# A change to a kernel

A Trainium2 kernel in raw Bass. Each change is traced through the code before it is run; then its result is given, and at the end why.

## The inputs

From the reference program:

~~~python
D_MODEL = 1024
BATCH = 1
SEQ = 256
DEPTH = 2
CHUNK = 64
N_MIXERS = 2
N_LAYERS_A = (DEPTH + 1) // 2
N_LAYERS_B = DEPTH // 2
SGU_BLOCK = 128
SGU_WIDTH = 2 * D_MODEL
SGU_GROUPS = 16
SGU_GROUP_DIM = SGU_WIDTH // SGU_GROUPS
RWKV_HEAD_DIM = 64
RWKV_HEADS = D_MODEL // RWKV_HEAD_DIM
DECAY_LORA = 64
AAA_LORA = 64
MV_LORA = 32
GATE_LORA = 128
FFN_HIDDEN = 4 * D_MODEL
RMS_EPS = 1e-6
LN_EPS = 1e-5
GN_EPS = 64e-5
DEPTH_2 = 1
ATTN_HEADS = 8
HEAD_DIM = 64
ATTN_WIDTH = ATTN_HEADS * HEAD_DIM
Q_BLOCK = 128
POOL_WINDOWS = (2, 4, 8, 16)
POOL_GROUPS = len(POOL_WINDOWS)
POOL_WIDTH = D_MODEL - ATTN_WIDTH
POOL_GROUP_DIM = POOL_WIDTH // POOL_GROUPS
IN_WIDTH = 3 * ATTN_WIDTH + ATTN_HEADS + POOL_WIDTH
N_EXPERT_GROUPS = 4
EXPERTS_PER_GROUP = 8
TOP_K_EXPERT = 2
D_EXPERT = 256
N_MOD = 6
EPS = 1e-6
NEG_INF = -1e30
FGATE_BIAS_INIT = 3.0
_drawn_inputs = setup_inputs
def setup_inputs(seed=0):
    out = dict(first_inputs(seed))
    for name, value in second_inputs(seed + 1).items():
        if name != "x":
            out[name + "_2"] = value
    return out
def setup_inputs(seed=0):
    import zlib
    import numpy as np
    out = dict(_drawn_inputs(seed))
    spreads = {}
    factors = {'sgu_b_in': 4.034,
     'sgu_ln_g': 3.485,
     'sgu_ln_b': 6.029,
     'rwkv_w_lora_a': 8.0,
     'rwkv_w_lora_b': 8.0,
     'rwkv_a0': 3.892,
     'rwkv_k_k': 4.035,
     'rwkv_k_a': 3.482,
     'rwkv_ln_g': 4.721,
     'rwkv_ln_b': 7.67,
     'norm_mix_g_2': 8.0,
     'norm_ffn_g_2': 4.723,
     'norm_final_g_2': 8.534,
     'b_fgate_2': 37.508,
     'pool_scale_2': 2.828,
     'b_router_group_2': 8.0,
     'b_router_expert_2': 8.0}
    for name, (base, spread) in spreads.items():
        noise = np.random.default_rng([zlib.crc32(name.encode()), seed]).standard_normal(out[name].shape)
        drawn = base * np.exp(spread * noise) if base else spread * noise
        out[name] = __import__('jax').numpy.asarray(drawn.astype(out[name].dtype))
    for name, factor in factors.items():
        out[name] = (out[name] * factor).astype(out[name].dtype)
    return out
~~~

## The kernel

This version passes the check below. Parts that the changes do not touch are left out, as marked.

~~~python
from contextlib import ExitStack
import numpy as np
import concourse.bass as bass
from concourse import mybir
F32 = mybir.dt.float32
F32R = mybir.dt.float32r
ALU = mybir.AluOpType
ACT = mybir.ActivationFunctionType
AX = mybir.AxisListType
P = 128
SEQ, D = 256, 1024
TT = SEQ // P
KT = D // P
# ... lines 14 to 16 left out
HEADS, HD = 16, 64
CH = 64
NCH = SEQ // CH
AH = 8
AW = AH * HD
PG = 4
# ... lines 23 to 35 left out
AHEAD = 3
SLOT = 2048
STAGES = [("sgu_v", 8), ("sgu_u", 8), ("sgu_out", 8), ("ffn0", 32), ("rwkv_k", 4), ("rwkv_r", 4),
          ("rwkv_v", 4), ("rwkv_o", 4), ("ffn1", 32), ("in2", 8), ("out2", 4)]
FIRST, PIECES = {}, 0
for _name, _count in STAGES:
    FIRST[_name] = PIECES
# ... lines 43 to 53 left out
CST, NCST = {}, 0
for _name, _count in CONSTS:
    CST[_name] = NCST
# ... lines 57 to 77 left out
    half = np.arange(P)[:, None] // HD
# ... lines 79 to 84 left out
def pool_matrices():
    out = np.zeros((PG, SEQ, SEQ), np.float32)
# ... lines 87 to 91 left out
    return np.ascontiguousarray(out.reshape(PG, TT, P, SEQ).transpose(2, 1, 0, 3))
def attention_constants():
    t, s = np.arange(P)[:, None], np.arange(P)[None, :]
    diag = np.where(s <= t, 0.0, NEG)
# ... lines 96 to 108 stand in the diff
          "rwkv_g_lora_a", "rwkv_g_lora_b", "final_norm_g", "norm_final_g_2",
          "b_ada_2"]
def build(nc, a, out):
    with ExitStack() as ctx:
        sems = {}
        def sem(name):
            if name not in sems:
                sems[name] = ctx.enter_context(nc.semaphore(name))
            return sems[name]
# ... lines 118 to 127 left out
        X = sb("X", TT * D)
        arena_at = where[0]
        arena = sb("arena", 11 * SLOT + SLOT // 2)
        cst = sb("cst", NCST)
# ... lines 132 to 136 left out
        zeros, zero_cols = zeros_bf[:, :], zeros_bf[:, 0:1].to_broadcast([P, 512])
        assert where[0] <= nc.sbuf_usable_end, where[0]
        Xv = X[:, :].rearrange("p (t d) -> p t d", t=TT)
        def slot(i, n=1):
            return arena[:, i * SLOT:(i + n) * SLOT]
        def slot_r(name, i, cols, skip=0):
            return sb(name, cols, F32R, at=arena_at + 4 * (i * SLOT + skip))
        def tiles(ap, k=KT):
            return ap.rearrange("p (k t) -> p k t", k=k)
# ... lines 146 to 148 left out
        def colv(name, j):
            return col[:, COL[name] + j:COL[name] + j + 1]
        ident = cc("ident")
# ... lines 152 to 161 left out
        gst = small[:, 128:224]
# ... lines 163 to 166 left out
        HhT, HlT = tiles(Hh[:, :]), tiles(Hl[:, :])
# ... lines 168 to 196 left out
        MASKED = {"Arb": (r_Arb, "incl_upper", 8), "Aak": (r_Aak, "strict_upper", 16), "Ark": (r_Ark, "incl_upper", 16)}
        MATRIX_STEPS = [("M", 0, 0), ("B", 0, 2), ("M", 1, 6), ("B", 1, 0), ("K", 0, 4), ("K", 1, 0)]
# ... lines 199 to 202 left out
        NR = NG + EXPERTS
        W_SMALL = KT * AH + KT * NR + PG * P
        B_SMALL = AH + NR
        s_w = slot(1)[:, 0:W_SMALL]
        s_b = slot(1)[:, W_SMALL:W_SMALL + B_SMALL]
# ... lines 208 to 210 left out
        w_pool = s_w[:, KT * (AH + NR):].rearrange("p (g n) -> p g n", g=PG)
        causal = s_c[:, 0:3 * P]
        cum = s_c[:, 3 * P:3 * P + TT * SEQ].rearrange("p (t n) -> p t n", t=TT)
        f_cols = s_c[:, 3 * P + TT * SEQ:]
# ... lines 215 to 219 left out
        finrow_first, finrow = arena[:, 11 * SLOT:11 * SLOT + D], slot(10)[:, 0:D]
        scaled_x = tiles(slot(9), TT)
        rstd_first = scr[:, 80:82]
        ss_first, std_first, eps_first = scr[:, 82:84], scr[:, 84:86], scr[:, 86:88]
# ... lines 224 to 239 stand in the diff
        iota = small[:, 384:640]
        slots12 = scr[:, 0:4].rearrange("p (w t) -> p w t", w=2)
        wslot = scr[:, 128:132].rearrange("p (b n) -> p b n", b=2)
        G12 = slot(8)[:, 0:4 * QUAD].rearrange("p (w t n) -> p w t n", w=2, t=TT)
        Gw = [slot(8)[:, (4 + 2 * b) * QUAD:(6 + 2 * b) * QUAD] for b in range(2)]
        token_weight = [arena[:, 11 * SLOT + 204 + 2 * w:11 * SLOT + 206 + 2 * w] for w in range(2)]
        Grs = [slot_r(f"Gr{b}", 9, TT * QUAD, TT * QUAD * b) for b in range(2)]
        GrT = [tiles(g[:, :], TT) for g in Grs]
        scatter = [slot_r(f"scatter{b}", 9, TT * QUAD, TT * QUAD * (b + 2)) for b in range(2)]
        picked = [tiles(slot(4 + b)) for b in range(2)]
# ... lines 250 to 264 left out
        C2h, C2l = slot_r("C2h", 8, SLOT), slot_r("C2l", 9, SLOT)
        C2hT, C2lT = tiles(C2h[:, :]), tiles(C2l[:, :])
        ro = arena[:, 11 * SLOT:11 * SLOT + D]
        ps = ctx.enter_context(nc.psum_tensor("ps", [P, 8, 512], F32))
# ... lines 269 to 277 left out
        hi_done, lo_done, used = sem("hi_done"), sem("lo_done"), sem("pieces_done")
# ... lines 279 to 300 left out
        def _(sp):
            def load(n, src, i=None, k=KT, per=0):
                if i is not None:
                    sp.wait_ge(lo_done, i * per + (n - RING + 1))
                elif n >= RING:
                    sp.wait_ge(*low_of(n - RING))
                sp.dma_start(piece(raw, n, k), src).then_inc(raw_in[n % RING], 16)
            sp.dma_start(Xv[:, 0, :], a["x"][0][0:P, :]).then_inc(sem("x_in0"), 16)
            sp.dma_start(ident, a["consts"][:, CST["ident"]:CST["ident"] + P]).then_inc(sem("ident_in"), 16)
# ... lines 310 to 364 left out
                ada_loads(1, i)
            w = krows(a["w_in_2"][0])
            for c in range(8):
# ... lines 368 to 378 stand in the diff
            def pair_loads(v, b, gate_up_free, down_free):
                sp.wait_ge(sem("gate_up_mm"), gate_up_free)
                for j in range(2):
                    for s_ in range(2):
                        expert_part(j, b + s_, v[s_])
                sp.wait_ge(sem("down_mm"), down_free)
                for s_ in range(2):
                    expert_part(2, b + s_, v[s_])
            for b in range(4):
                for j in range(3):
# ... lines 389 to 391 left out
                    else:
                        sp.wait_ge(used, PIECES - RING + n % RING + 1)
# ... lines 394 to 411 left out
        def _(pool):
            def lo(n, i=None):
                pool.wait_ge(hi_done, n + 1 if i is None else i * RING + (n + 1))
                pool.tensor_tensor(wlo[n % RING][:, :], raw[n % RING][:, :],
                                   whi[n % RING][:, :].bitcast(F32), ALU.subtract).then_inc(lo_done, 1)
# ... lines 417 to 422 left out
            pool.wait_ge(used, FIRST["rwkv_o"])
            for ap, odd in ((r_X, 1), (r_Y, 0)):
                pool.tensor_copy(ap.rearrange("p t h (s two) -> p (t h) s two", two=2)[:, :, :, odd],
                                 cc("ident64").rearrange("p (s two) -> p s two", two=2)[:, :, odd].unsqueeze(1
                                 ).to_broadcast([P, TT * HEADS, CH // 2])).then_inc(sem("Q_zero"), 1)
            for lv in range(1, 5):
                pool.memset(r_Q[lv].rearrange("p t h s -> p (t h s)"), 0.0).then_inc(sem("Q_zero"), 1)
            for name in ("Arb", "Aak", "Ark"):
                dst, mask, copied = MASKED[name]
# ... lines 432 to 445 left out
        def _(act):
            def hi(n, i=0, per=0):
                if isinstance(i, int):
                    n += per * i
                    if n >= PIECES:
                        return
                    act.wait_ge(raw_in[n % RING], 16 * (n // RING + 1))
                    if n >= RING:
                        act.wait_ge(used, n - RING + 1)
                else:
                    act.wait_ge(raw_in[n % RING], i * (16 * per // RING) + 16 * (n // RING + 1))
                    act.wait_ge(used, i * per + (n - RING + 1))
                act.activation(whi[n % RING][:, :], raw[n % RING][:, :], ACT.Copy).then_inc(hi_done, 1)
# ... lines 459 to 462 left out
                        act.wait_ge(sem("zeros"), 1)
# ... lines 464 to 480 left out
            act.wait_ge(sem("zeros"), 1)
# ... lines 482 to 553 left out
            def rwkv():
# ... lines 555 to 617 left out
                for q in range(4):
                    act.activation(r_ktm[:, q // 2, by_heads(q), :], turned(4 + q).rearrange("p (h s) -> p h s", h=8),
                                   ACT.Copy).then_inc(sem("turned"), 1)
                for q in range(4):
                    act.activation(r_AU[:, q // 2, by_heads(q), 0, :], turned(8 + q).rearrange("p (h s) -> p h s", h=8),
                                   ACT.Copy).then_inc(sem("turned"), 1)
# ... lines 624 to 626 left out
                for q in range(4):
                    src = turned(16 + q).rearrange("p (f n) -> p f n", f=2)
# ... lines 629 to 631 left out
                for q in range(4):
                    act.activation(r_AU[:, q // 2, by_heads(q), 1, :], turned(20 + q).rearrange("p (h s) -> p h s", h=8),
                                   ACT.Copy).then_inc(sem("turned"), 1)
# ... lines 635 to 642 left out
                for b in range(4):
# ... lines 644 to 646 left out
                    act.activation(gst[:, 32 + 8 * b:40 + 8 * b], gst[:, 64 + 8 * b:72 + 8 * b], ACT.Sqrt, bias=gn_eps,
                                   scale=1.0 / HD).then_inc(sem("gn_std"), 1)
# ... lines 649 to 655 left out
            def gates_and_mixer():
# ... lines 657 to 661 left out
                for t in range(TT):
                    act.wait_ge(x_part, 4 * 3 + 2 * t + 2)
                    act.activation(tiles(slot(4), 2)[:, t, :], Xv[:, t, :], ACT.Square, scale=D ** -0.5,
                                   accum_out=ss_first[:, t:t + 1]).then_inc(sem("norm_ss"), 1)
# ... lines 666 to 668 left out
                for t in range(TT):
                    act.wait_ge(sem("scaled_x"), t + 1)
                    act.activation(tiles(slot(4), 2)[:, t, :], scaled_x[:, t, :], ACT.Square, scale=D ** -0.5,
                                   accum_out=ss[:, t:t + 1]).then_inc(sem("norm_ss"), 1)
                    act.wait_ge(sem("norm_ss"), TT * nth(4) + t - 1)
                    act.wait_ge(sem("eps_first"), t + 1)
                    act.activation(std[:, t:t + 1], ss[:, t:t + 1], ACT.Sqrt, bias=eps_first[:, t:t + 1]
                                   ).then_inc(sem("norm_std"), 1)
                act.wait_ge(sem("modcol"), 2)
# ... lines 678 to 709 stand in the diff
                gains(5, r_h, lambda j: gain2[:, 8 + j:9 + j], lambda j: modcol[:, 24 + j:25 + j])
                act.wait_ge(sem("norm_xn"), TT * 6)
                for t in range(TT):
                    act.activation(tiles(XhT[:, t, :]), by_rows(t), ACT.Copy, scale=rstd[:, t:t + 1]
                                   ).then_inc(sem("x_hi"), 1)
                act.dma_start(finrow, a["norm_final_g_2"].unsqueeze(0).to_broadcast([P, D])
                              ).then_inc(sem("fin_in"), 16)
                act.wait_ge(sem("ro_logits"), 1)
                act.activation(ro[:, 72:80], ro[:, 72:80], ACT.Exp).then_inc(sem("ro_exp"), 1)
                act.wait_ge(sem("ro_logits"), 2)
                act.activation(ro[:, 200:202], ro[:, 200:202], ACT.Exp).then_inc(sem("ro_exp"), 1)
# ... lines 721 to 729 left out
                def two_quads(i):
                    for q in range(2):
                        for pr in range(2):
# ... lines 733 to 740 left out
                            for half in range(2):
                                ins = act.activation(Yh[:, 512 * half:512 * (half + 1)], ps[:, 4 + half, :], ACT.Copy,
                                                     scale=wslot[:, q, pr:pr + 1])
# ... lines 744 to 759 left out
        def _(dve):
            chained = [0]
            chain = sem("dve_chain")
            def do(ins):
                chained[0] += 1
                ins.then_inc(chain, 1)
            def settle():
                dve.wait_ge(chain, chained[0])
# ... lines 768 to 789 left out
            dve.memset(zeros, 0.0).then_inc(sem("zeros"), 1)
# ... lines 791 to 933 left out
            def rwkv():
# ... lines 935 to 1021 left out
                            do(dve.tensor_tensor(r_M[:, t, g::2, :], src[g], wide(cc("strict_lower")), ALU.mult))
# ... lines 1023 to 1116 left out
                for b in range(4):
                    group = slice(8 * b, 8 * (b + 1))
                    dve.wait_ge(sem("y_sq"), b + 1)
                    dve.tensor_reduce(var[:, group], eight(r_sq, b), AX.X, ALU.add).then_inc(sem("gn_var"), 1)
# ... lines 1121 to 1125 left out
                def gated(q):
# ... lines 1127 to 1132 left out
                    dve.tensor_tensor(src, src, r_gT[:, 2 * q:2 * q + 2, :], ALU.mult).then_inc(sem("y_gated"), 1)
                def low(q):
                    dve.wait_ge(sem("y_hi"), q + 1)
                    dve.tensor_tensor(ClT[:, 2 * q:2 * q + 2, :], ps[:, 4 + q, :].rearrange("p (f n) -> p f n", f=2),
                                      ChT[:, 2 * q:2 * q + 2, :].bitcast(F32), ALU.subtract).then_inc(sem("rwkv_T"), 1)
# ... lines 1138 to 1160 left out
            def gated_add(m, done, before, last):
                tmp = tiles(slot(7 if m else 4), 4)
                for b in range(4):
                    if m == 0 and b < 3:
                        dve.wait_ge(acc_done, before + b + 1)
                    else:
                        dve.wait_ge(done, last if m == 0 else b + 1)
# ... lines 1168 to 1171 left out
            def mixer2():
# ... lines 1173 to 1180 left out
                do(dve.reciprocal(rstd_first, std_first))
                modulation(1)
                scales(4)
                for j in range(KT):
# ... lines 1185 to 1187 left out
                    settle()
                    dve.tensor_tensor(HlT[:, j, :], r_h[:, j, :], HhT[:, j, :].bitcast(F32), ALU.subtract
                                      ).then_inc(sem("norm_h"), 1)
# ... lines 1191 to 1272 stand in the diff
                scales(5)
                logits = ro[:, 0:72].rearrange("p (t n) -> p t n", t=TT)
                lg, le = logits[:, :, 0:NG], logits[:, :, NG:].rearrange("p t (g e) -> p t g e", g=NG)
# ... lines 1276 to 1300 left out
                dve.tensor_tensor(gexp, lg, spread(gmax, NG), ALU.subtract).then_inc(sem("ro_logits"), 1)
# ... lines 1302 to 1312 left out
                dve.tensor_tensor(e2, m2, m1, ALU.subtract).then_inc(sem("ro_logits"), 1)
# ... lines 1314 to 1451 left out
            def transposed_split(name, dh, dl):
                for q in range(4):
                    dve.wait_ge(sem(f"{name}_tp"), q + 1)
                    both = slice(2 * q, 2 * q + 2)
                    src = ps[:, 4 + q, :].rearrange("p (f t) -> p f t", f=2)
                    do(dve.tensor_copy(dh[:, both, :], src))
                    settle()
                    dve.tensor_tensor(dl[:, both, :], src, dh[:, both, :].bitcast(F32),
                                      ALU.subtract).then_inc(sem(f"{name}_T"), 1)
# ... lines 1461 to 1466 left out
        def _(pe):
# ... lines 1468 to 1471 left out
            def have(n, i=None, per=0):
                if i is None:
                    pe.wait_ge(*low_of(n))
                else:
                    pe.wait_ge(lo_done, i * per + (n + 1))
                return n
            def feature_tiles(n, bank, xh, xl, wait_k=None):
                wh, wl = piece(whi, n, KT), piece(wlo, n, KT)
                for f in range(2):
                    for k in range(KT):
                        if wait_k and f == 0:
                            wait_k(k)
                        c = slice(P * f, P * (f + 1))
# ... lines 1485 to 1493 stand in the diff
                        c = slice(P * t, P * (t + 1))
# ... lines 1495 to 1503 stand in the diff
                            w = slice(512 * half, 512 * (half + 1))
                            ins = mm3(ps[:, 2 * t + half, :], xh[:, k, c], xl[:, k, c], wh[:, k, w], wl[:, k, w],
                                      first and k == 0, last and k == 1)
                        if 2 * t + half == 3:
                            ins.then_inc(used, 1)
                        elif mark:
                            ins.then_inc(acc_done, 1)
# ... lines 1511 to 1523 left out
            pe.wait_ge(sem("zeros"), 1)
            h_ready = norm(0)
            for c in range(8):
# ... lines 1527 to 1529 left out
                token_tiles(n, 2 * (c // 2 % 2), HhT, HlT, c % 2, h_ready if c < 2 else None).then_inc(used, 1)
            for c in range(8):
# ... lines 1532 to 1534 left out
                feature_tiles(n, 4 + c % 4, HhT, HlT).then_inc(used, 1)
# ... lines 1536 to 1887 left out
            def mixer2():
# ... lines 1889 to 1897 left out
                h_ready = norm(4)
                def f_gate():
                    pe.wait_ge(sem("small_in"), 48)
                    pe.wait_ge(sem("gates_done"), 1)
                    for t in range(TT):
                        for k in range(KT):
# ... lines 1904 to 1982 stand in the diff
                for t in range(TT):
                    for k in range(KT):
# ... lines 1985 to 1989 left out
                for t in range(TT):
                    for s_ in range(TT):
# ... lines 1992 to 2013 left out
                def scatter_add(buf, pair, finish=False):
                    for t in range(TT):
                        w = scatter[buf][:, SEQ * pair + P * t:SEQ * pair + P * (t + 1)]
                        for half in range(2):
                            h = slice(512 * half, 512 * (half + 1))
                            pe.matmul(ps[:, 2 * t + half, :], w, Yh[:, h], start=False, stop=False,
                                      skip_group_check=True)
                            pe.matmul(ps[:, 2 * t + half, :], w, Yl[:, h], start=False, stop=False,
                                      skip_group_check=True)
                            if finish:
                                pe.matmul(ps[:, 2 * t + half, :], zeros, zero_cols, start=False, stop=True,
                                          skip_group_check=True).then_inc(sem("moe_done"), 1)
# ... lines 2026 to 2092 left out
    def columns(v):
        return np.asarray(v, np.float32).reshape(-1, P).T
# ... lines 2095 to 2130 left out
~~~

## The check

Each version is built for the chip and then run in the instruction-level simulator with its race detector on. The run must end, and the outputs must be finite and agree with the reference within bounds. A version can fail by a data race, a semaphore race, a deadlock, NaN or inf, wrong values, a read of memory that it has not written, or a refusal by the build. The simulator fills memory that was never written with NaN and refuses most reads of bytes that still belong to an earlier tile. The race detector takes semaphore waits and drains, with what follows from them, as order. Queue order serves between TensorE's matmuls and transposes, except in the row-tile case below; on another engine it does not order a compute instruction's write after an earlier compute instruction's read, whatever the distance. It also counts as data races, when nothing orders them, two engines on one PSUM bank and 32-partition quadrant, reads included; two matmuls from different row tiles of one tiling mode into one bank and quadrant; and two Pool instructions in which different Q7 cores both read or both write the same 16 partitions, the cores being counted from each operand's start partition. A wait on an engine's compute instruction covers its earlier compute instructions. Most reads of SBUF or PSUM bytes last written under another tensor's name are refused, padding included.

## Change 1, to the kernel above

~~~diff
--- before.py
+++ after.py
@@ -96,13 +96,17 @@
     mask = np.concatenate([diag, np.zeros((P, P)), diag], 1)
     cum = (np.arange(SEQ)[:, None] <= np.arange(SEQ)[None, :]) * 1.0
     cum = cum.reshape(TT, P, SEQ).transpose(1, 0, 2).reshape(P, TT * SEQ)
-    rows = np.zeros((P, 2 + AH))
-    rows[AH:2 * AH, 0] = 1.0
-    rows[0:AH, 1] = 1.0
-    for h in range(AH):
-        rows[h, 2 + h] = rows[AH + h, 2 + h] = 1.0
+    rows = np.zeros((P, 2 + AH // 2))
+    for odd in range(2):
+        base = HD * odd
+        rows[base + AH:base + 2 * AH, 0] = 1.0
+        rows[base:base + AH, 1] = 1.0
+        for j in range(AH // 2):
+            h = 2 * j + odd
+            rows[base + h, 2 + j] = rows[base + AH + h, 2 + j] = 1.0
     return np.concatenate([mask, cum, rows], 1).astype(np.float32)
-ATTC = 3 * P + TT * SEQ + 2 + AH
+ATTC = 3 * P + TT * SEQ + 2 + AH // 2
+FR = HD + 2 * AH
 DIRECT = ["x", "ffn_w1", "ffn_w2", "sgu_w_in", "sgu_b_in", "sgu_b_s", "sgu_w_out", "rwkv_w_rkv",
           "rwkv_w_o", "w_ada_2", "w_in_2", "w_out_2", "w_expert_gate_2", "w_expert_up_2",
           "w_expert_down_2", "rwkv_w_lora_a", "rwkv_w_lora_b", "rwkv_a_lora_a", "rwkv_a_lora_b",
@@ -224,16 +228,23 @@
         qT, kT = tiles(slot(5)[:, 0:1024], 4), tiles(slot(5)[:, 1024:2048], 4)
         vtm, utm = tiles(slot(6)[:, 0:1024], TT), tiles(slot(6)[:, 1024:2048], TT)
         poolm = slot(7).rearrange("p (t g n) -> p t g n", t=TT, g=PG)
-        lf2 = arena[:, 11 * SLOT:11 * SLOT + 64].rearrange("p (t n) -> p t n", t=TT)
-        f_tmp = arena[:, 11 * SLOT + 64:11 * SLOT + 128]
-        f_a = arena[0:2 * AH, 11 * SLOT + 128:11 * SLOT + 384]
-        f_b = arena[0:2 * AH, 11 * SLOT + 384:11 * SLOT + 640]
-        f_bh = tiles(slot(4), AH)[0:2 * AH]
-        prob = slot(2)[:, 0:6 * P].rearrange("p (b n) -> p b n", b=2)
-        probT = slot(3)[:, 0:6 * P].rearrange("p (b n) -> p b n", b=2)
-        pdiff = slot(2)[:, 1024:1536].rearrange("p (b n) -> p b n", b=2)
-        pmix = slot(3)[:, 1024:1536].rearrange("p (b n) -> p b n", b=2)
-        att_stat = gst[:, 0:8].rearrange("p (b n) -> p b n", b=2)
+        f_at = 11 * SLOT
+        lf2 = arena[:, f_at:f_at + TT * 2 * FR].rearrange("p (t n) -> p t n", t=TT)
+        f_tmp = arena[:, f_at + 320:f_at + 336]
+        f_a = arena[0:FR, f_at + 384:f_at + 640]
+        f_b = arena[0:FR, f_at + 640:f_at + 896]
+        f_bh = tiles(slot(4)[:, 0:4 * SEQ], 4)[0:FR]
+        prob_at = CST["strict_lower"]
+        def prob(h):
+            if h // 2 % 2 == 0:
+                return slot(8)[:, 384 * (h % 2):384 * (h % 2 + 1)]
+            return cst[:, prob_at + 384 * (h % 2):prob_at + 384 * (h % 2 + 1)]
+        def probT(h):
+            place, n = (slot(0), h) if h < 5 else (slot(9), h - 5) if h < 7 else (slot(4)[:, 1024:SLOT], 0)
+            return place[:, 384 * n:384 * (n + 1)]
+        pdiff = slot(4)[:, 1408:1920].rearrange("p (b n) -> p b n", b=2)
+        att_max, att_sum = gst[:, 0:2 * AH], gst[:, 2 * AH:4 * AH].rearrange("p (t h) -> p t h", t=TT)
+        att_out = tiles(slot(5)[:, 0:1024], TT)
         moe_index = nc.alloc_sbuf_tensor_at("moe_index", [P, EXTRA + 1], mybir.dt.int32, offset=where[0])
         where[0] += 64
         assert where[0] <= nc.sbuf_usable_end, where[0]
@@ -368,11 +379,12 @@
                 if c < 4:
                     load(FIRST["in2"] + c, w[:, :, 256 * c:256 * (c + 1)])
                 else:
-                    at = 512 * (c // 2) + (AH if c >= 6 else 0)
+                    at = 3 * 512 + AH if c < 6 else 2 * 512
                     load(FIRST["in2"] + c, w[:, 4 * (c % 2):4 * (c % 2) + 4, at:at + 512], k=4)
             w = krows(a["w_out_2"][0])
             for c in range(4):
-                load(FIRST["out2"] + c, w[:, 2 * c:2 * c + 2, :], k=2)
+                k = (2 * c + KT // 2) % KT
+                load(FIRST["out2"] + c, w[:, k:k + 2, :], k=2)
             def expert_part(j, b, v):
                 sp.dma_start(w_e[b][j][:, :].rearrange("p (o n) -> p o n", o=1), w_expert[j][:, bass.ds(v, 1), :]
                              ).then_inc(sem(f"w_in{b // 2}{j}"), 16)
@@ -678,32 +690,55 @@
                 gains(4, HhT, lambda j: gain2[:, j:j + 1], lambda j: modcol[:, j:j + 1])
                 act.wait_ge(sem("gate_mm"), 9)
                 act.dma_start(slot(7), a["pool_matrices"]).then_inc(sem("pool_in"), 16)
-                for c in range(8):
-                    act.wait_ge(used, FIRST["in2"] + c + 1)
-                    if c < 4:
-                        act.activation((qT if c < 2 else kT)[:, 2 * (c % 2):2 * (c % 2) + 2, :],
-                                       ps[:, 4 + c, :].rearrange("p (f n) -> p f n", f=2), ACT.Copy,
-                                       scale=HD ** -0.5 if c < 2 else 1.0).then_inc(sem("in2_copied"), 1)
-                    elif c % 2:
-                        for t in range(TT):
-                            act.activation((vtm if c < 6 else utm)[:, t, :], ps[:, c - 1 + t, :], ACT.Copy
-                                           ).then_inc(sem("in2_copied"), 1)
-                    hi(FIRST["in2"] + c + AHEAD)
-                    if c == 3:
-                        fl = f_tmp[:, 16:32].rearrange("p (t n) -> p t n", t=TT)
+                IN, OUT = FIRST["in2"], FIRST["out2"]
+                fl = f_tmp.rearrange("p (t n) -> p t n", t=TT)
+                for c in range(4):
+                    act.wait_ge(used, IN + c + 1)
+                    act.activation((qT if c < 2 else kT)[:, 2 * (c % 2):2 * (c % 2) + 2, :],
+                                   ps[:, 4 + c, :].rearrange("p (f n) -> p f n", f=2), ACT.Copy,
+                                   scale=HD ** -0.5 if c < 2 else 1.0).then_inc(sem("in2_copied"), 1)
+                    hi(IN + c + AHEAD)
+                    if c == 0:
                         act.wait_ge(sem("f_negabs"), 1)
                         act.activation(fl, fl, ACT.Exp).then_inc(sem("f_ln"), 1)
                         act.wait_ge(sem("f_ln"), 1)
                         act.activation(fl, fl, ACT.Ln, bias=1.0).then_inc(sem("f_ln"), 1)
-                for h in range(AH):
-                    st = att_stat[:, h % 2, :]
-                    act.wait_ge(sem("att_max"), h + 1)
-                    p_ = prob[:, h % 2, :]
-                    act.activation(p_[:, 0:P], p_[:, 0:P], ACT.Exp, bias=st[:, 0:1], accum_out=st[:, 2:3])
-                    act.activation(p_[:, P:3 * P], p_[:, P:3 * P], ACT.Exp, bias=st[:, 1:2],
-                                   accum_out=st[:, 3:4]).then_inc(sem("att_exp"), 1)
-                for c in range(4):
-                    hi(FIRST["out2"] + c + AHEAD)
+                def exponentials(p):
+                    for h in (2 * p, 2 * p + 1):
+                        act.wait_ge(sem("att_max"), h + 1)
+                        for t, at in ((0, slice(0, P)), (1, slice(P, 3 * P))):
+                            ins = act.activation(prob(h)[:, at], ps[:, 2 * (p % 2) + h % 2, at], ACT.Exp,
+                                                 bias=att_max[:, 2 * h + t:2 * h + t + 1],
+                                                 accum_out=att_sum[:, t, h:h + 1])
+                        ins.then_inc(sem("att_exp"), 1)
+                def token_copies(dst, first):
+                    for t in range(TT):
+                        act.activation(dst[:, t, :], ps[:, first + t, :], ACT.Copy).then_inc(sem("in2_copied"), 1)
+                def pool_high(g):
+                    act.wait_ge(sem("pmix_mm"), g + 1)
+                    act.activation(C2hT[:, 4 + g, :], ps[:, 6 + g % 2, SEQ:2 * SEQ], ACT.Copy, scale=colv("pool_scale", g)
+                                   ).then_inc(sem("c2_hi"), 1)
+                exponentials(0)
+                hi(IN + 7)
+                exponentials(1)
+                act.wait_ge(used, IN + 6)
+                token_copies(utm, 6)
+                exponentials(2)
+                hi(OUT)
+                exponentials(3)
+                hi(OUT + 1)
+                pool_high(0)
+                pool_high(1)
+                act.wait_ge(used, IN + 8)
+                token_copies(vtm, 4)
+                pool_high(2)
+                pool_high(3)
+                hi(OUT + 2)
+                hi(OUT + 3)
+                for j in range(4):
+                    act.wait_ge(sem("att_tp"), j // 2 + 1)
+                    act.activation(C2hT[:, j, :], ps[:, 6 + j // 2, SEQ * (j % 2):SEQ * (j % 2 + 1)], ACT.Copy
+                                   ).then_inc(sem("c2_hi"), 1)
             def moe():
                 act.dma_start(iota, a["iota"]).then_inc(sem("iota_in"), 16)
                 squares(5, 5)
@@ -1191,82 +1226,91 @@
                 gate_rows()
                 for t in range(TT):
                     do(dve.tensor_scalar(Xv[:, t, :], scaled_x[:, t, :], rstd_first[:, t:t + 1], None, ALU.mult))
-                z = f_tmp[:, 0:16].rearrange("p (t n) -> p t n", t=TT)
-                e = f_tmp[:, 16:32].rearrange("p (t n) -> p t n", t=TT)
+                z = ps[:, 3, 0:16].rearrange("p (t n) -> p t n", t=TT)
+                e = f_tmp.rearrange("p (t n) -> p t n", t=TT)
                 dve.wait_ge(sem("small_in"), 48)
+                do(dve.memset(lf2, 0.0))
                 dve.wait_ge(sem("f_mm"), 1)
-                do(dve.memset(lf2, 0.0))
-                do(dve.tensor_tensor(z, ps[:, 3, 0:16].rearrange("p (t n) -> p t n", t=TT),
-                                     s_b[:, 0:AH].unsqueeze(1).to_broadcast([P, TT, AH]), ALU.add))
-                settle()
-                do(dve.tensor_scalar(e, z, -1.0, None, ALU.mult))
-                settle()
-                dve.tensor_tensor(e, e, z, ALU.min).then_inc(sem("f_negabs"), 1)
+                do(dve.tensor_tensor(z, z, s_b[:, 0:AH].unsqueeze(1).to_broadcast([P, TT, AH]), ALU.add))
+                settle()
+                dve.scalar_tensor_tensor(e, z, -1.0, z, ALU.mult, ALU.min).then_inc(sem("f_negabs"), 1)
+                dve.wait_ge(sem("f_negabs"), 1)
                 do(dve.tensor_scalar(z, z, 0.0, None, ALU.min))
                 settle()
                 dve.wait_ge(sem("f_ln"), 2)
-                do(dve.tensor_tensor(lf2[:, :, 0:AH], z, e, ALU.subtract))
-                dve.tensor_tensor(lf2[:, :, 24:32], e, z, ALU.subtract).then_inc(sem("f_log"), 1)
+                for odd in range(2):
+                    at = HD * odd
+                    do(dve.tensor_tensor(lf2[:, :, at:at + AH], z, e, ALU.subtract))
+                    at = FR + HD * odd + AH
+                    ins = dve.scalar_tensor_tensor(lf2[:, :, at:at + AH], z, -1.0, e, ALU.mult, ALU.add)
+                    if odd == 0:
+                        do(ins)
+                settle()
+                ins.then_inc(sem("f_log"), 1)
                 dve.wait_ge(sem("F_mm"), 1)
-                do(dve.tensor_scalar(f_a, ps[0:16, 3, 0:SEQ], f_cols[0:16, 0:1], None, ALU.add))
-                do(dve.tensor_scalar(f_b, ps[0:16, 2, 0:SEQ], f_cols[0:16, 1:2], None, ALU.add))
-                settle()
-                for h in range(AH):
-                    ins = dve.tensor_scalar(f_bh[:, h, :], f_b, f_cols[0:16, 2 + h:3 + h], None, ALU.mult)
+                do(dve.tensor_scalar(f_a, ps[0:FR, 3, 0:SEQ], f_cols[0:FR, 0:1], None, ALU.add))
+                do(dve.tensor_scalar(f_b, ps[0:FR, 2, 0:SEQ], f_cols[0:FR, 1:2], None, ALU.add))
+                settle()
+                for j in range(AH // 2):
+                    ins = dve.tensor_scalar(f_bh[:, j, :], f_b, f_cols[0:FR, 2 + j:3 + j], None, ALU.mult)
                 ins.then_inc(sem("f_log"), 1)
-                for g in range(PG):
+                def maxima(p):
+                    for h in (2 * p, 2 * p + 1):
+                        score = ps[:, 2 * (p % 2) + h % 2, 0:3 * P]
+                        dve.wait_ge(sem("score_mm"), p + 1)
+                        do(dve.tensor_tensor(score, score, causal, ALU.add))
+                        settle()
+                        do(dve.tensor_reduce(att_max[:, 2 * h:2 * h + 1], score[:, 0:P], AX.X, ALU.max, negate=True))
+                        settle()
+                        dve.tensor_reduce(att_max[:, 2 * h + 1:2 * h + 2], score[:, P:3 * P], AX.X, ALU.max, negate=True
+                                          ).then_inc(sem("att_max"), 1)
+                def transposed(p):
+                    dve.wait_ge(sem("probT_mm"), p + 1)
+                    for h in (2 * p, 2 * p + 1):
+                        ins = dve.tensor_copy(probT(h), ps[:, 2 * (p % 2) + h % 2, 0:3 * P])
+                        if h % 2 == 0:
+                            do(ins)
+                    ins.then_inc(sem("probT"), 1)
+                def difference(g):
                     dve.wait_ge(sem("pool_mm"), g + 1)
                     if g >= 2:
                         dve.wait_ge(sem("pmix_mm"), g - 1)
-                    dve.tensor_copy(pdiff[:, g % 2, :], ps[:, 4 + g % 2, 0:SEQ]).then_inc(sem("pdiff"), 1)
-                    dve.wait_ge(sem("pmix_mm"), g + 1)
-                    do(dve.tensor_scalar(pmix[:, g % 2, :], ps[:, 6 + g % 2, 0:SEQ], colv("pool_scale", g), None,
-                                         ALU.mult))
-                    settle()
-                    do(dve.tensor_copy(C2hT[:, 4 + g, :], pmix[:, g % 2, :]))
-                    settle()
-                    dve.tensor_tensor(C2lT[:, 4 + g, :], pmix[:, g % 2, :], C2hT[:, 4 + g, :].bitcast(F32),
-                                      ALU.subtract).then_inc(sem("pool_done"), 1)
-                def softmax_in(h):
-                    p_, st = prob[:, h % 2, :], att_stat[:, h % 2, :]
-                    dve.wait_ge(sem("score_mm"), h + 1)
-                    if h >= 2:
-                        dve.wait_ge(sem("probT_mm"), h - 1)
-                    do(dve.tensor_tensor(p_, ps[:, h % 2, 0:3 * P], causal, ALU.add))
-                    settle()
-                    do(dve.tensor_tensor(p_, ps[:, 2 + h % 2, 0:3 * P], p_, ALU.add))
-                    settle()
-                    do(dve.tensor_reduce(st[:, 0:1], p_[:, 0:P], AX.X, ALU.max, negate=True))
-                    dve.tensor_reduce(st[:, 1:2], p_[:, P:3 * P], AX.X, ALU.max, negate=True
-                                      ).then_inc(sem("att_max"), 1)
-                def softmax_scale(h):
-                    p_, st = prob[:, h % 2, :], att_stat[:, h % 2, :]
-                    dve.wait_ge(sem("att_exp"), h + 1)
-                    do(dve.reciprocal(st[:, 2:4], st[:, 2:4]))
-                    settle()
-                    do(dve.tensor_scalar(p_[:, 0:P], p_[:, 0:P], st[:, 2:3], None, ALU.mult))
-                    dve.tensor_scalar(p_[:, P:3 * P], p_[:, P:3 * P], st[:, 3:4], None, ALU.mult
-                                      ).then_inc(sem("prob"), 1)
-                def softmax_out(h):
-                    dve.wait_ge(sem("probT_mm"), h + 1)
-                    if h >= 2:
-                        dve.wait_ge(sem("av_mm"), h - 1)
-                    dve.tensor_copy(probT[:, h % 2, :], ps[:, 4 + h % 2, 0:3 * P]).then_inc(sem("probT"), 1)
-                    if h % 2:
-                        dve.wait_ge(sem("av_mm"), h + 1)
-                        j = h // 2
-                        src = ps[:, 6 + j % 2, 0:SEQ]
-                        do(dve.tensor_copy(C2hT[:, j, :], src))
-                        settle()
-                        dve.tensor_tensor(C2lT[:, j, :], src, C2hT[:, j, :].bitcast(F32),
-                                          ALU.subtract).then_inc(sem("att_done"), 1)
-                dve.wait_ge(sem("pool_done"), PG)
-                softmax_in(0)
-                for h in range(AH):
-                    softmax_scale(h)
-                    if h + 1 < AH:
-                        softmax_in(h + 1)
-                    softmax_out(h)
+                    dve.tensor_copy(pdiff[:, g % 2, :], ps[:, 6 + g % 2, 0:SEQ]).then_inc(sem("pdiff"), 1)
+                def pool_low(g):
+                    dve.wait_ge(sem("c2_hi"), g + 1)
+                    dve.scalar_tensor_tensor(C2lT[:, 4 + g, :], ps[:, 6 + g % 2, SEQ:2 * SEQ], colv("pool_scale", g),
+                                             C2hT[:, 4 + g, :].bitcast(F32), ALU.mult, ALU.subtract
+                                             ).then_inc(sem("c2_lo"), 1)
+                settle()
+                maxima(0)
+                maxima(1)
+                transposed(0)
+                maxima(2)
+                transposed(1)
+                maxima(3)
+                transposed(2)
+                difference(0)
+                difference(1)
+                transposed(3)
+                pool_low(0)
+                pool_low(1)
+                difference(2)
+                difference(3)
+                pool_low(2)
+                pool_low(3)
+                dve.wait_ge(sem("att_exp"), AH)
+                do(dve.reciprocal(att_sum, att_sum))
+                settle()
+                for t in range(TT):
+                    dve.wait_ge(sem("av_mm"), t + 1)
+                    dve.tensor_tensor(att_out[:, t, :].rearrange("p (h s) -> p h s", h=AH),
+                                      ps[:, 4 + t, :].rearrange("p (h s) -> p h s", h=AH),
+                                      att_sum[:, t, :].unsqueeze(2).to_broadcast([P, AH, HD]), ALU.mult
+                                      ).then_inc(sem("att_scaled"), 1)
+                for j in range(4):
+                    dve.wait_ge(sem("c2_hi"), 4 + j + 1)
+                    dve.tensor_tensor(C2lT[:, j, :], ps[:, 6 + j // 2, SEQ * (j % 2):SEQ * (j % 2 + 1)],
+                                      C2hT[:, j, :].bitcast(F32), ALU.subtract).then_inc(sem("c2_lo"), 1)
                 settle()
                 gated_add(0, used, ACC_BEFORE["out2"], PIECES)
             def moe():
@@ -1485,9 +1529,9 @@
                         ins = mm3(ps[:, bank, 256 * f:256 * (f + 1)], wh[:, k, c], wl[:, k, c],
                                   xh[:, k, :], xl[:, k, :], k == 0, k == KT - 1)
                 return ins
-            def token_tiles(n, bank, xh, xl, half, wait_k=None):
+            def token_tiles(n, bank, xh, xl, half, wait_k=None, ts=range(TT)):
                 wh, wl = piece(whi, n, 4), piece(wlo, n, 4)
-                for t in range(TT):
+                for t in ts:
                     for k in range(4):
                         if wait_k and t == 0:
                             wait_k(4 * half + k)
@@ -1495,9 +1539,9 @@
                         ins = mm3(ps[:, bank + t, :], xh[:, 4 * half + k, c], xl[:, 4 * half + k, c],
                                   wh[:, k, :], wl[:, k, :], half == 0 and k == 0, half == 1 and k == 3)
                 return ins
-            def accumulate(n, xh, xl, first, last, mark=False):
+            def accumulate(n, xh, xl, first, last, mark=False, ts=range(TT)):
                 wh, wl = piece(whi, n, 2), piece(wlo, n, 2)
-                for t in range(TT):
+                for t in ts:
                     for half in range(2):
                         for k in range(2):
                             c = slice(P * t, P * (t + 1))
@@ -1904,79 +1948,122 @@
                             ins = pe.matmul(ps[:, 3, AH * t:AH * (t + 1)], r_h[:, k, P * t:P * (t + 1)], w_f[:, k, :],
                                             start=k == 0, stop=k == KT - 1)
                     ins.then_inc(sem("f_mm"), 1)
-                for c in range(8):
-                    n = have(FIRST["in2"] + c)
-                    if c < 4:
-                        feature_tiles(n, 4 + c, HhT, HlT, h_ready if c == 0 else None).then_inc(used, 1)
-                    else:
-                        pe.wait_ge(sem("in2_copied"), 2 * (c // 2) - 2)
-                        token_tiles(n, 4 + 2 * (c // 2 % 2), HhT, HlT, c % 2).then_inc(used, 1)
-                    if c == 0:
-                        f_gate()
-                    if c == 5:
-                        pe.wait_ge(sem("f_log"), 1)
-                        for b, at in ((3, 0), (2, 16)):
-                            for t in range(TT):
-                                ins = pe.matmul(ps[0:16, b, 0:SEQ], lf2[:, t, at:at + 16], cum[:, t, :],
-                                                start=t == 0, stop=t == TT - 1)
-                        ins.then_inc(sem("F_mm"), 1)
-                pe.wait_ge(sem("in2_copied"), 8)
-                pe.wait_ge(sem("pool_in"), 16)
+                def scores(p):
+                    if p >= 2:
+                        pe.wait_ge(sem("probT"), p - 1)
+                    pe.wait_ge(sem("in2_copied"), 3 if p < 2 else 4)
+                    blocks = ((slice(0, P), 0, P), (slice(P, 3 * P), 1, SEQ))
+                    for o, t, s_ in blocks:
+                        tok = slice(P * t, P * (t + 1))
+                        for odd in range(2):
+                            f = slice(HD * odd, HD * (odd + 1))
+                            pe.matmul(ps[:, 2 * (p % 2) + odd, o], qT[f, p, tok], kT[f, p, 0:s_], start=o.start == 0,
+                                      stop=False, skip_group_check=True)
+                    for o, t, s_ in blocks:
+                        tok = slice(P * t, P * (t + 1))
+                        for odd in range(2):
+                            f = slice(HD * odd, HD * odd + 2 * AH)
+                            ins = pe.matmul(ps[:, 2 * (p % 2) + odd, o], f_a[f, tok], f_bh[f, p, 0:s_], start=False,
+                                            stop=True, skip_group_check=True)
+                    ins.then_inc(sem("score_mm"), 1)
+                def prob_transposes(p):
+                    pe.wait_ge(sem("att_exp"), 2 * p + 2)
+                    for h in (2 * p, 2 * p + 1):
+                        for b in range(3):
+                            ins = pe.transpose(ps[:, 2 * (p % 2) + h % 2, P * b:P * (b + 1)], prob(h)[:, P * b:P * (b + 1)],
+                                               ident)
+                    ins.then_inc(sem("probT_mm"), 1)
                 def pool_mean(g):
+                    if g >= 2:
+                        pe.wait_ge(sem("c2_lo"), g - 1)
                     for t in range(TT):
-                        ins = pe.matmul(ps[:, 4 + g % 2, 0:SEQ], utm[:, t, P * g:P * (g + 1)], poolm[:, t, g, :],
+                        ins = pe.matmul(ps[:, 6 + g % 2, 0:SEQ], utm[:, t, P * g:P * (g + 1)], poolm[:, t, g, :],
                                         start=t == 0, stop=t == TT - 1)
                     ins.then_inc(sem("pool_mm"), 1)
                 def pool_mix(g):
                     pe.wait_ge(sem("pdiff"), g + 1)
-                    pe.matmul(ps[:, 6 + g % 2, 0:SEQ], w_pool[:, g, :], pdiff[:, g % 2, :],
+                    pe.matmul(ps[:, 6 + g % 2, SEQ:2 * SEQ], w_pool[:, g, :], pdiff[:, g % 2, :],
                               start=True, stop=True).then_inc(sem("pmix_mm"), 1)
+                def weighted_values():
+                    pe.wait_ge(sem("in2_copied"), 8)
+                    pe.wait_ge(sem("probT"), 4)
+                    for t in range(TT):
+                        for h in range(AH):
+                            o = ps[:, 4 + t, HD * h:HD * (h + 1)]
+                            for b in range(t + 1):
+                                ins = pe.matmul(o, probT(h)[:, P * (t + b):P * (t + b + 1)], vtm[:, b, HD * h:HD * (h + 1)],
+                                                start=b == 0, stop=b == t)
+                        ins.then_inc(sem("av_mm"), 1)
+                def out_transposes():
+                    for t in range(TT):
+                        pe.wait_ge(sem("att_scaled"), t + 1)
+                        if t == 0:
+                            pe.wait_ge(sem("c2_lo"), 4)
+                        for j in range(4):
+                            ins = pe.transpose(ps[:, 6 + j // 2, SEQ * (j % 2) + P * t:SEQ * (j % 2) + P * (t + 1)],
+                                               att_out[:, t, P * j:P * (j + 1)], ident)
+                            if t == TT - 1 and j % 2:
+                                ins.then_inc(sem("att_tp"), 1)
+                for c in range(4):
+                    n = have(FIRST["in2"] + c)
+                    feature_tiles(n, 4 + c, HhT, HlT, h_ready if c == 0 else None).then_inc(used, 1)
+                    if c == 0:
+                        f_gate()
+                    if c == 2:
+                        pe.wait_ge(sem("f_log"), 1)
+                        for b, at in ((3, 0), (2, FR)):
+                            for t in range(TT):
+                                ins = pe.matmul(ps[0:FR, b, 0:SEQ], lf2[:, t, at:at + FR], cum[:, t, :],
+                                                start=t == 0, stop=t == TT - 1)
+                        ins.then_inc(sem("F_mm"), 1)
+                def columns(c, t):
+                    n = have(FIRST["in2"] + c)
+                    ins = token_tiles(n, 6 if c < 6 else 4, HhT, HlT, c % 2, None, (t,))
+                    if t == 1:
+                        ins.then_inc(used, 1)
+                pe.wait_ge(sem("f_log"), 2)
+                scores(0)
+                pe.wait_ge(sem("in2_copied"), 4)
+                columns(4, 0)
+                scores(1)
+                columns(4, 1)
+                prob_transposes(0)
+                columns(5, 0)
+                scores(2)
+                columns(5, 1)
+                prob_transposes(1)
+                columns(6, 0)
+                scores(3)
+                columns(6, 1)
+                prob_transposes(2)
+                pe.wait_ge(sem("in2_copied"), 6)
+                pe.wait_ge(sem("pool_in"), 16)
                 pool_mean(0)
                 pool_mean(1)
-                for g in range(PG):
-                    if g >= 2:
-                        pe.wait_ge(sem("pool_done"), g - 1)
-                    pool_mix(g)
-                    if g + 2 < PG:
-                        pool_mean(g + 2)
-                pe.wait_ge(sem("f_log"), 2)
-                def scores(h):
-                    f, j = slice(HD * (h % 2), HD * (h % 2 + 1)), h // 2
-                    if h >= 2:
-                        pe.wait_ge(sem("att_max"), h - 1)
-                    for o, t, s_ in ((slice(0, P), 0, P), (slice(P, 3 * P), 1, SEQ)):
-                        tok = slice(P * t, P * (t + 1))
-                        pe.matmul(ps[:, h % 2, o], qT[f, j, tok], kT[f, j, 0:s_], start=True, stop=True)
-                    for o, t, s_ in ((slice(0, P), 0, P), (slice(P, 3 * P), 1, SEQ)):
-                        tok = slice(P * t, P * (t + 1))
-                        ins = pe.matmul(ps[:, 2 + h % 2, o], f_a[:, tok], f_bh[:, h, 0:s_], start=True, stop=True)
-                    ins.then_inc(sem("score_mm"), 1)
-                pe.wait_ge(sem("pool_done"), PG)
-                scores(0)
-                scores(1)
-                for h in range(AH):
-                    pe.wait_ge(sem("prob"), h + 1)
-                    if h >= 2:
-                        pe.wait_ge(sem("probT"), h - 1)
-                    for b in range(3):
-                        ins = pe.transpose(ps[:, 4 + h % 2, P * b:P * (b + 1)], prob[:, h % 2, P * b:P * (b + 1)], ident)
-                    ins.then_inc(sem("probT_mm"), 1)
-                    if h + 2 < AH:
-                        scores(h + 2)
-                    pe.wait_ge(sem("probT"), h + 1)
-                    j, f = h // 2, slice(HD * (h % 2), HD * (h % 2 + 1))
-                    if j >= 2:
-                        pe.wait_ge(sem("att_done"), j - 1)
-                    V = [vtm[:, t, HD * h:HD * (h + 1)] for t in range(TT)]
-                    o, pT = ps[f, 6 + j % 2, 0:SEQ], probT[:, h % 2, :]
-                    pe.matmul(o[:, 0:P], V[0], pT[:, 0:P], start=True, stop=True)
-                    pe.matmul(o[:, P:SEQ], V[0], pT[:, P:2 * P], start=True, stop=False)
-                    pe.matmul(o[:, P:SEQ], V[1], pT[:, 2 * P:3 * P], start=False, stop=True).then_inc(sem("av_mm"), 1)
-                for c in range(4):
+                columns(7, 0)
+                prob_transposes(3)
+                pool_mix(0)
+                pool_mix(1)
+                columns(7, 1)
+                pool_mean(2)
+                pool_mean(3)
+                pe.wait_ge(sem("probT"), 4)
+                def project(c, ts=range(TT)):
                     n = have(FIRST["out2"] + c)
-                    if c < 2:
-                        pe.wait_ge(sem("att_done"), 4)
-                    accumulate(n, C2hT[:, 2 * c:2 * c + 2, :], C2lT[:, 2 * c:2 * c + 2, :], c == 0, c == 3, c == 3)
+                    k = (2 * c + KT // 2) % KT
+                    if c != 1 or 0 in ts:
+                        pe.wait_ge(sem("c2_lo"), (2, 4, 6, 8)[c])
+                    accumulate(n, C2hT[:, k:k + 2, :], C2lT[:, k:k + 2, :], c == 0, c == 3, c == 3, ts)
+                project(0, (0,))
+                pool_mix(2)
+                pool_mix(3)
+                project(0, (1,))
+                weighted_values()
+                project(1, (0,))
+                out_transposes()
+                project(1, (1,))
+                project(2)
+                project(3)
             def moe():
                 norm(5)
                 pe.wait_ge(sem("norm_hi"), 4 * 6)
~~~

### Trace

1. Hunks in order.
- `attention_constants`: `rows` shrinks to 2 + 4 columns. Heads now sit at partition bases 0 and 64. ATTC = 384+512+6, and FR = 80.
- Buffer views: `lf2` is 320 columns, `f_tmp` 16, `f_a`/`f_b` have 80 rows, and `f_bh` is in slot 4. `prob` moves to slot 8 or `cst`, `probT` to slots 0, 9 and 4, `pdiff` to slot 4, and `att_out` to slot 5.
- SP: in2 pieces 4,5 load u and 6,7 load v. out2 pieces rotate by four k tiles.
- ACT: new in2 copies, `exponentials` out of PSUM, `pool_high`, and final `C2hT` copies with `c2_hi`.
- DVE: `z` lives in PSUM bank 3. `maxima`, `transposed`, `difference`, `pool_low`, attention scaling and `c2_lo` are new.
- `token_tiles` and `accumulate` take `ts`.
- PE: scores in banks 0-3, u and pool in 6,7, v and weighted values in 4,5, output transposes in 6,7, projection in 0-3.

2. Constants and gates. For odd=1, `lf2` first-block columns 64..71 hold z−e and columns 80+72..80+79 hold e−z. After the cumulative matmul, `f_a` rows 64..71 hold F, and rows 72..79 become 1 through `f_cols` column 0. `f_b` holds the complement. Column 2+j keeps rows base+h and base+8+h with h=2j+odd. The K=16 product is therefore F_t − F_s for the right head. Extents: 320, 336, 640, 896, all below 1024.

3. `dve.scalar_tensor_tensor(e, z, -1.0, z, ALU.mult, ALU.min)` has both tensor inputs at `ps[:, 3, 0:16]`. Is that legal? The Trainium skill's PSUM page says a VectorE instruction may take one tensor input from PSUM; a second reads as zeros and no error is reported. With zeros, e = min(−z, 0), which equals −|z| when z > 0. The inputs scale `b_fgate_2` by 37.508, and FGATE_BIAS_INIT = 3.0 suggests a bias near 112, so the values may survive. Whether the builder refuses it is not shown. This stays a real fault against the hardware rule, with an uncertain effect here. The later uses, `z, e` and `z, -1.0, e`, have one PSUM input each.

4. Order of the gate. The second write of `z` waits on `f_negabs`, then settles. ACT rewrites `fl` under `f_negabs`, and DVE waits `f_ln` 2. PE overwrites bank 3 only after `f_log` 1, whose instruction follows every DVE read of `z`. `scores(0)` waits `f_log` 2, which follows the DVE reads of banks 2 and 3.

5. Scores, first trip: p=0 writes banks 0 (even) and 1 (odd). `start=o.start == 0` clears each bank once, the 128:384 block overwrites clear bits, and the K=16 matmuls accumulate. Even and odd row tiles go to different banks. At p=2, banks 0,1 return after `probT` ≥ 1, which `transposed(0)` gives. At p=3, banks 2,3 return after `probT` ≥ 2. qT needs copies 1,2; kT for pairs 0,1 needs copy 3, and pairs 2,3 need copy 4: the waits 3 and 4 match.

6. Softmax. `exponentials` waits `att_max` h+1, so DVE is finished with that head's bank; DVE's next head is in the other bank. Transposes wait `att_exp` 2p+2 and write the same banks after ACT has read them. DVE reads after `probT_mm` p+1. Slot 8 `prob` is later overwritten by C2h, and slot 9 `probT` by C2l, only after `att_tp`, which follows all PE reads. The `cst` layout and the earlier contents of slot 0 are left out, so no claim is made on them.

7. Deadlock walk. ACT's `used` IN+6 needs `columns(5, 1)`, which comes after `scores(2)`, which needs `probT` 1 from DVE's third call; DVE needs `att_exp` 2 from ACT's earlier `exponentials(0)`. `prob_transposes(3)` needs `att_exp` 8, `maxima(3)` and `scores(3)`, all issued before. `difference(0)` follows `transposed(2)`, while PE has already issued `prob_transposes(2)` and `pool_mean(0)`. ACT's `used` IN+8 follows `pool_mix(1)`, which needs only `pdiff` 2. RING itself is unprinted; on the printed order no cycle appears.

8. Pool banks. g=0: mean into bank 6, DVE copies it, `pdiff` 1, mix into bank 6, ACT reads under `pmix_mm` 1, then DVE reads under `c2_hi` 1. g=2 reuses bank 6 after `c2_lo` 1. g=1 and g=3 do the same in bank 7. Within a bank only one g is live, so the engines take turns here.

9. Weighted values. Copies 4+2+2 = 8 close `in2_copied` 8. Banks 4,5 are then free of ACT. Each head finishes before the next head's `start`, so cleared bits do no harm. DVE scales bank 4+t after `av_mm` t+1.

10. Final split. Bank `6 + j // 2` now holds two j at once: bank 6 has j=0 (columns 0:256) and j=1 (256:512). ACT waits `sem("att_tp"), j // 2 + 1`, copies j=0 with `c2_hi` reaching 5, and goes straight on to j=1, since `att_tp` ≥ 1 already holds. DVE waits `sem("c2_hi"), 4 + j + 1`; for j=0 that is 5, so it reads `ps[:, 6, 0:256]` at once. Does anything order this DVE read against ACT's read of `ps[:, 6, 256:512]`? ACT waits on no DVE semaphore in this loop, and DVE waits for 6 only at j=1. Nothing does. All 128 partitions are involved, so same bank and same quadrants. The PSUM page counts ScalarE-read with VectorE-read at disjoint columns as a collision, and the check counts reads too. The same pair recurs in bank 7: DVE j=2 (`c2_hi` 7) against ACT j=3. Other pairs are ordered or in different banks.

11. Projection. k rotates 4,6,0,2 in both the load and `accumulate`; `c2_lo` waits 2,4,6,8 match the production order. `start` at c=0 holds for each bank.

12. Weighing. The unordered ACT and DVE reads of bank 6 are in the printed lines on every schedule. The double PSUM input of step 3 could be refused at build, which would come first, but the rule as stated is silent zeros. The forecast is a PSUM bank data race between ACT's j=1 copy and DVE's j=0 subtraction.

Verdict before the run: it fails with a data race (chance of passing: 6 in 100).

### Result

The version was refused by the build.

~~~text
AssertionError: scalar_tensor_tensor: in0 and in1 cannot both be in PSUM; an instruction reads at most one non-scalar input from PSUM (copy one to SBUF first)
  line 2215, in kernel: build(nc, dram, out)
  line 794, in build: @block.vector
  line 1508, in _: mixer2()
  line 1236, in mixer2: dve.scalar_tensor_tensor(e, z, -1.0, z, ALU.mult, ALU.min).then_inc(sem("f_negabs"), 1)
~~~

## Trying a fix

Step 3 of the trace found this fault. The refused line, 1236 in `mixer2`, passes `z` as in0 and in1, and the change put `z` at `ps[:, 3, 0:16]`, so both inputs are in PSUM. Through `e` in SBUF, two instructions need one PSUM input each.

~~~diff
--- before.py
+++ after.py
@@ -1234,5 +1234,7 @@
                 do(dve.tensor_tensor(z, z, s_b[:, 0:AH].unsqueeze(1).to_broadcast([P, TT, AH]), ALU.add))
                 settle()
-                dve.scalar_tensor_tensor(e, z, -1.0, z, ALU.mult, ALU.min).then_inc(sem("f_negabs"), 1)
+                do(dve.tensor_scalar(e, z, -1.0, None, ALU.mult))
+                settle()
+                dve.tensor_tensor(e, e, z, ALU.min).then_inc(sem("f_negabs"), 1)
                 dve.wait_ge(sem("f_negabs"), 1)
                 do(dve.tensor_scalar(z, z, 0.0, None, ALU.min))
~~~

The negation reads only `z` from PSUM, `settle()` orders it, and the minimum reads `e` from SBUF and `z` from PSUM, so the refusal goes. `f_negabs` still counts one. The patch leaves the unordered reads of step 10: ACT copies j=1 from bank 6 while DVE subtracts j=0 there. A data race on that bank is the likely next result, which weighs heavily against a pass. Chance of passing: 6 in 100.

The patched version failed with a data race.

~~~text
PsumBankConflict: PSUM bank conflict (core 0): DVE READ(ps) and the earlier Activation READ(ps) both use PSUM bank 6, partitions 0-31, and nothing orders them: the earlier instruction is Activation instruction #424 and engine DVE is only synchronized with Activation instructions through #423. Two engines may not access one 2048-byte PSUM bank within the same 32-partition quadrant at the same time, reads included and whether or not their bytes overlap (here partitions 0-127 on Activation and 0-127 on DVE): the bank is one single-ported RAM per partition and the hardware does not arbitrate. On trn2 the NEFF runs to completion and NRT reports TRAINIUM_NC_ERROR_TYPE_PSUM_COLLISION (NRT_EXEC_COMPLETED_WITH_ERR, code 1004), a colliding read can return corrupted data and a colliding Activation or DVE write is mostly dropped; measured for every pairing of a PE write, an Activation read or write and a DVE read or write in one block, clean across quadrants and across banks. Order the two with a semaphore wait, or put them on different banks. (neuron-cc's scheduler fences such pairs, in a pass 
~~~

### A second try, on top of the first

The refusal is gone, so the first cause held; the fault it hid, which step 10 of the trace found, now shows. ACT copies j=0 and j=1 out of bank 6 back to back, since `att_tp` 1 admits both. DVE waits only for `c2_hi` 4 + 0 + 1 = 5, which the j=0 copy gives, and then reads columns 0:256 of bank 6. ACT's read of columns 256:512 would need `c2_hi` 6; it is evidently Activation #424, with DVE synchronized only through #423. Disjoint columns do not help. Bank 7 has the same slip: DVE's j=2 waits for 7, while ACT's j=3 copy gives 8. DVE has to wait for both copies of its bank: 6 for j=0 and 1, and 8 for j=2 and 3. One wait in the loop mends both banks.

~~~diff
--- before.py
+++ after.py
@@ -1311,5 +1311,5 @@
                                       ).then_inc(sem("att_scaled"), 1)
                 for j in range(4):
-                    dve.wait_ge(sem("c2_hi"), 4 + j + 1)
+                    dve.wait_ge(sem("c2_hi"), 4 + 2 * (j // 2 + 1))
                     dve.tensor_tensor(C2lT[:, j, :], ps[:, 6 + j // 2, SEQ * (j % 2):SEQ * (j % 2 + 1)],
                                       C2hT[:, j, :].bitcast(F32), ALU.subtract).then_inc(sem("c2_lo"), 1)
~~~

The waits become 6, 6, 8, 8, so DVE enters bank 6 or 7 only after ACT's last copy there. ACT's four copies wait only on `att_tp`, never on this DVE loop, so no cycle arises, and `c2_hi` does reach 8. Tiles and counts stay as they were. What remains is the unrun tail: the projection, `gated_add` and `moe`, whose left-out lines may still read bytes that the change moved. Chance of passing: 80 in 100.

The patched version passed the check.

The run confirms that the patched version passes the check; it was not run on a chip. The two patches cure both faults, and the second gives up only the overlap of DVE's first subtraction in each bank with ACT's second copy there. The last forecast puts the whole projection in "the unrun tail", but PE issues `project(0, (0,))`, `project(0, (1,))` and `project(1, (0,))` before `out_transposes()`, so before the reads that raced.

## Why change 1 failed

The build enforces the limit of one non-scalar PSUM input, and reading the same view twice gives no exemption. The Trainium skill's PSUM page states the limit for VectorE, but says that a second PSUM input reads as zeros with no error reported. Before the change `z` lay in `f_tmp[:, 0:16]`, in SBUF.

The second fault falls under the bank rule: two engines may not use one PSUM bank and 32-partition quadrant unordered, reads included. Before the change DVE made both the copy into `C2hT` and the subtraction, so ACT did not read those banks there.

On a chip. The build refuses this version, so no program exists and nothing reaches a chip.

The trace in hindsight. Step 3 found the exact line and the exact limit, but treated it as silent zeros with an uncertain effect. Step 12 then ranked it below the bank collision, although a refusal at build precedes any simulated access and the check lists a refusal by the build among the ways to fail. The printed definition of `z` and the fused call were enough to see the illegal pair; that the builder refuses it is known from the message.

Step 10's fault was real as well: with the operands mended, the second run reported it in bank 6. The patched version orders each bank's two ACT copies before DVE's reads there. Steps 3 and 10 decide the case, and their findings hold; the forecast had the order of the two reports wrong.

To carry over. When a change moves a VectorE operand from SBUF into PSUM or fuses two instructions, count the PSUM tensor inputs of every instruction that reads it, the same view twice included. Rank an illegal operand pair that the build can refuse ahead of any race.
